# A change to a kernel

A Trainium2 kernel in Tile. Each change is traced through the code before it is run; then its result is given, and at the end why.

## The inputs

From the reference program:

~~~python
D_MODEL = 1024
BATCH = 1
SEQ = 1024
DEPTH = 1
N_META = 16
D_MIX = D_MODEL
EPS = 1e-6
DIFF_HEADS = 4
DIFF_QK_DIM = 64
DIFF_V_DIM = 2 * DIFF_QK_DIM
DIFF_WIDTH = DIFF_HEADS * DIFF_V_DIM
ATTN_BLOCK = 128
REL_BUCKETS = 32
REL_MAX_DIST = 128
HGRN_HEADS = 4
HGRN_EXPAND = 128
HGRN_WIDTH = D_MIX - DIFF_WIDTH
HGRN_HEAD_V = HGRN_WIDTH // HGRN_HEADS
HGRN_KDIM = HGRN_HEADS * HGRN_EXPAND
HGRN_CHUNK = 16
COL_SIZES = [DIFF_HEADS * 2 * DIFF_QK_DIM,
             DIFF_HEADS * 2 * DIFF_QK_DIM,
             DIFF_WIDTH,
             HGRN_KDIM,
             HGRN_KDIM,
             HGRN_WIDTH,
             HGRN_WIDTH]
IN_COLS = sum(COL_SIZES)
SPLITS = [int(s) for s in np.cumsum(COL_SIZES)[:-1]]
D_FF = 2816
CONV_WIDTH = 3
kernel_name = "hymba_diffattn_hgrn2_convffn_layer"
_drawn_inputs = setup_inputs
def setup_inputs(seed: int = 0) -> dict:
    key = jax.random.key(seed)
    ks = jax.random.split(key, 17)
    f32 = jnp.float32
    def nrm(k, shape, s):
        return jax.random.normal(k, shape, f32) * s
    def gain(k, shape):
        return 1.0 + 0.02 * jax.random.normal(k, shape, f32)
    return {
        "x": nrm(ks[0], (BATCH, SEQ, D_MODEL), 1.0),
        "meta_tokens": nrm(ks[1], (N_META, D_MODEL), 1.0),
        "rel_bias_table": nrm(ks[2], (REL_BUCKETS, DIFF_HEADS), 0.5),
        "hgrn_lb_logits": nrm(ks[3], (DEPTH + 1, HGRN_KDIM), 0.1),
        "ln_mix_pre": gain(ks[4], (DEPTH, D_MODEL)),
        "ln_mix_post": gain(ks[5], (DEPTH, D_MODEL)),
        "w_in": nrm(ks[6], (DEPTH, D_MODEL, IN_COLS), D_MODEL ** -0.5),
        "diff_lambda": nrm(ks[7], (DEPTH, 4, DIFF_QK_DIM), 0.1),
        "diff_subln": gain(ks[8], (DEPTH, DIFF_V_DIM)),
        "hgrn_gnorm": gain(ks[9], (DEPTH, HGRN_HEAD_V)),
        "w_out": nrm(ks[10], (DEPTH, D_MIX, D_MODEL), D_MIX ** -0.5),
        "ln_ffn_pre": gain(ks[11], (DEPTH, D_MODEL)),
        "ln_ffn_post": gain(ks[12], (DEPTH, D_MODEL)),
        "w_ffn_up": nrm(ks[13], (DEPTH, D_MODEL, 2 * D_FF), D_MODEL ** -0.5),
        "ffn_conv_w": nrm(ks[14], (DEPTH, CONV_WIDTH, 2 * D_FF), CONV_WIDTH ** -0.5),
        "ffn_conv_b": nrm(ks[15], (DEPTH, 2 * D_FF), 0.01),
        "w_ffn_down": nrm(ks[16], (DEPTH, D_FF, D_MODEL), D_FF ** -0.5),
    }
def setup_inputs(seed=0):
    import zlib
    import numpy as np
    out = dict(_drawn_inputs(seed))
    spreads = {}
    factors = {'ln_mix_post': 3.299,
     'diff_subln': 4.154,
     'hgrn_gnorm': 5.17,
     'ln_ffn_pre': 3.39,
     'ln_ffn_post': 4.999,
     'ffn_conv_b': 6.939}
    for name, (base, spread) in spreads.items():
        noise = np.random.default_rng([zlib.crc32(name.encode()), seed]).standard_normal(out[name].shape)
        drawn = base * np.exp(spread * noise) if base else spread * noise
        out[name] = __import__('jax').numpy.asarray(drawn.astype(out[name].dtype))
    for name, factor in factors.items():
        out[name] = (out[name] * factor).astype(out[name].dtype)
    return out
~~~

## The kernel

This version passes the check below. Parts that the changes do not touch are left out, as marked.

~~~python
import math
from contextlib import ExitStack
import concourse.bass as bass
import concourse.tile as tile
from concourse import mybir
from concourse._compat import with_exitstack
from concourse.masks import make_identity
F32 = mybir.dt.float32
F32R = mybir.dt.float32r
I32 = mybir.dt.int32
AF = mybir.ActivationFunctionType
ALU = mybir.AluOpType
AX = mybir.AxisListType
PSUM = bass.MemoryType.PSUM
P = 128
META = 16
SEQ = 1024
L = META + SEQ
D = 1024
KD = D // P
DFF = 2816
NF = DFF // P
HEADS = 4
NBLK = 9
EPS = 1e-6
BIG = 9.0e18
NEG = -3.0e38
GROUPS = [(0, 3), (3, 6), (6, 9)]
WIN = [(0, 342), (342, 342), (684, 340)]
AT = SEQ + 2
KORD = [4, 5, 6, 7, 0, 1, 2, 3]
def start(i):
    return 0 if i == 0 else META + P * (i - 1)
def rows(i):
    return META if i == 0 else P
def interleave(dense, sides, fill):
    sides = list(sides)
    live = True
    def feed(budget):
        nonlocal live
        while live and budget > 0:
            c = next(dense, False)
            if c is False:
                live = False
            elif c is None:
                return
            else:
                budget -= c
    while sides:
        for s in list(sides):
            if next(s, False) is False:
                sides.remove(s)
            feed(fill)
    feed(1e12)
@with_exitstack
def layer_kernel(ctx: ExitStack, tc: tile.TileContext, x, meta, table, lbl, gpre, gpost, win,
                 lamv, subln, gnorm, wout, gfpre, gfpost, wup, cw, cb, wdown, onehot, masks, out):
    nc = tc.nc
    V, A, G, T, SY = nc.vector, nc.scalar, nc.gpsimd, nc.tensor, nc.sync
    dump = globals().get("_DUMP")
    def pool(name, bufs, side="left", space=None):
        kw = {"side": side} if space is None else {"space": space}
        cm = tc.tile_pool(name=name, bufs=bufs, reuse_waits="tile", **kw)
        return cm, cm.__enter__()
    def close(*cms):
        for cm in cms:
            cm.__exit__(None, None, None)
    A.preload_act_table_set("natural_log_exp_and_others")
    ctx.enter_context(tc.manual_schedule(engines={mybir.EngineType.PE}))
    c_cm, cp = pool("const", 1)
    w_cm, wp = pool("weights", 1, "right")
    d_cm, dp = pool("scratch", 1, space=bass.MemoryType.DRAM)
    p_cm, pp = pool("ps", 2, space=PSUM)
    def const(shape, name, dt=F32):
        return cp.tile(shape, dt, tag=name, name=name)
# ... lines 76 to 91 left out
    hsc = dp.tile([SEQ, D], F32, tag="hsc", name="hsc")
    rsc = dp.tile([HEADS, P * 384], F32, tag="rsc", name="rsc")
    def ps_in(name):
        return pp.tile([P, 512], F32, tag="ip", name=name)
    def ps_m(name):
        return pp.tile([P, 512], F32, tag="m", name=name)
    def ps_s(name):
        return pp.tile([P, 2, 512], F32, tag="S", name=name)
    def split(hi, lo, raw, eng=None):
        A.copy(hi, raw)
        (eng or G).tensor_tensor(lo, raw, hi.bitcast(F32), op=ALU.subtract)
    def load_split(src, name, where=None, bufs=4):
        raw = wp.tile([P, 512], F32, tag="wr", name=f"wr_{name}", bufs=3)
        hi = (where or wp).tile([P, 512], F32R, tag="wh", name=f"wh_{name}", bufs=bufs)
        lo = (where or wp).tile([P, 512], F32R, tag="wl", name=f"wl_{name}", bufs=bufs)
        SY.dma_start(raw, src)
        split(hi, lo, raw)
        return hi, lo
    def rstd_of(dst, ss, n):
        A.activation(dst, ss, AF.Ln, bias=eps[: dst.shape[0]], scale=1.0 / n)
        A.activation(dst, dst, AF.Exp, scale=-0.5)
    mx_cm, mxp = pool("mix", 1)
    mixT = mxp.tile([P, 8, L], F32, tag="mixT", name="mixT")
    at_cm, atp = pool("at", 1)
    ahi = atp.tile([P, KD, L], F32R, tag="ahi", name="ahi")
    alo = atp.tile([P, KD, L], F32R, tag="alo", name="alo")
    h_cm, hp = pool("hgrn", 1, "right")
    z_cm, zp = pool("pre", 2, "right")
    def load_m(m, name, where=None, bufs=4):
        return [load_split(win[m][:, 512 * c: 512 * (c + 1)], f"{name}_{c}", where, bufs) for c in range(2)]
    def proj_group(g, parts, name, evac):
        b0, b1 = GROUPS[g]
        t0, t1 = start(b0), start(b1 - 1) + P
        n = t1 - t0
        pt = ps_in(f"pi_{name}_{g}")
        cost = max(115.0, 0.42 * n)
        for k in range(KD):
            hi, lo = parts[k // 4]
            s = slice(P * (k % 4), P * (k % 4 + 1))
            T.matmul(pt[:, :n], hi[:, s], ahi[:, k, t0:t1], start=(k == 0), stop=False)
            yield cost
            T.matmul(pt[:, :n], hi[:, s], alo[:, k, t0:t1], start=False, stop=False)
            yield cost
            T.matmul(pt[:, :n], lo[:, s], ahi[:, k, t0:t1], start=False, stop=(k == KD - 1))
            if k == KD - 1:
                evac(g, b0, b1, t0, t1, pt[:, :n])
            yield cost
    gb = zp.tile([P, D], F32, tag="gb", name="gb", bufs=1)
    first = {}
    def pre_block(i):
        r = rows(i)
        xt = zp.tile([P, D], F32, tag="xt", name=f"xt{i}", bufs=3)
        SY.dma_start(xt[:r], meta if i == 0 else x[P * (i - 1): P * i, :])
        if i == 0:
            SY.dma_start(gb, gpre.to_broadcast([P, D]))
        xs = zp.tile([P, D], F32, tag="xs", name=f"xs{i}")
        ss = zp.tile([P, 1], F32, tag="ss", name=f"ss{i}")
        A.activation(xs[:r], xt[:r], AF.Square, accum_out=ss[:r])
        rstd_of(ss[:r], ss[:r], D)
        V.scalar_tensor_tensor(xs[:r], xt[:r], ss[:r], gb[:r], ALU.mult, ALU.mult)
        for half in range(2):
            pt = ps_m(f"px{i}_{half}")
            for j in range(4):
                k = 4 * half + j
                T.transpose(pt[:, j * r:(j + 1) * r], xs[:r, P * k: P * (k + 1)], ident[:r, :r])
            pv = pt[:, : 4 * r].rearrange("p (k t) -> p k t", k=4)
            s = slice(start(i), start(i) + r)
            ks = slice(4 * half, 4 * half + 4)
            A.copy(ahi[:, ks, s], pv)
            V.tensor_tensor(alo[:, ks, s], pv, ahi[:, ks, s].bitcast(F32), op=ALU.subtract)
            yield
    def smalls():
        SY.dma_start(mask, masks)
        lg = zp.tile([P, 2, HEADS], F32, tag="lg", name="lg", bufs=1)
        SY.dma_start(lg, lbl)
        SY.dma_start(sub8, subln)
        V.tensor_scalar(sub8, sub8, 0.8, None, ALU.mult)
        SY.dma_start(gn, gnorm)
        SY.dma_start(cwt, cw)
        SY.dma_start(cbt, cb)
        lmx = zp.tile([P, HEADS], F32, tag="lmx", name="lmx", bufs=1)
        V.tensor_tensor(lmx, lg[:, 0], lg[:, 1], op=ALU.max)
        for l in range(2):
            V.tensor_tensor(lg[:, l], lg[:, l], lmx, op=ALU.subtract)
        A.activation(lg, lg, AF.Exp)
        V.tensor_tensor(lmx, lg[:, 0], lg[:, 1], op=ALU.add)
        V.reciprocal(lmx, lmx)
        V.tensor_tensor(lb, lg[:, 0], lmx, op=ALU.mult)
        V.tensor_scalar(omlb, lb, -1.0, 1.0, ALU.mult, ALU.add)
    def bias_tables():
        lv = zp.tile([P, 4, 64], F32, tag="lv", name="lv", bufs=1)
        SY.dma_start(lv, lamv.to_broadcast([P, 256]))
        le = zp.tile([P, 2], F32, tag="le", name="le", bufs=1)
        for l in range(2):
            V.tensor_tensor(lv[:, 2 * l], lv[:, 2 * l], lv[:, 2 * l + 1], op=ALU.mult)
            V.reduce_sum(le[:, l:l + 1], lv[:, 2 * l], axis=AX.X)
        A.activation(le, le, AF.Exp)
        V.tensor_tensor(nlam, le[:, 1:2], le[:, 0:1], op=ALU.subtract)
        V.tensor_scalar(nlam, nlam, -(0.8 - 0.6 * math.exp(0.0)), None, ALU.add)
        oh = zp.tile([32, 384], F32, tag="oh", name="oh", bufs=1)
        SY.dma_start(oh, onehot)
        tb = zp.tile([32, HEADS], F32, tag="tb", name="tb", bufs=1)
        SY.dma_start(tb, table)
        tbb = zp.tile([32, HEADS, P], F32, tag="tbb", name="tbb", bufs=1)
        V.tensor_copy(tbb, tb.rearrange("b (h o) -> b h o", o=1).to_broadcast([32, HEADS, P]))
        for h in range(HEADS):
            pt = ps_m(f"pb{h}")
            T.matmul(pt[:, :384], tbb[:, h], oh, start=True, stop=True)
            rb = zp.tile([P, 384], F32, tag="rb", name=f"rb{h}", bufs=1)
            V.tensor_copy(rb, pt[:, :384])
            V.tensor_scalar(rb[:, :256], rb[:, :256], rb[:, 0:1], None, ALU.subtract)
            G.memset(rb[:, 256:], NEG)
            SY.dma_start(rsc[h].rearrange("(p c) -> p c", p=P), rb)
            yield
    def to_nat(dst, srcT, b0, b1, name):
        pt = ps_m(f"pn_{name}")
        j0 = b0
        if b0 == 0:
            T.transpose(pt[:META, 256:384], srcT[:, :META], ident)
            A.copy(dst[:META, 0], pt[:META, 256:384])
            j0 = 1
        off = start(j0) - start(b0)
        n = b1 - j0
        for j in range(n):
            T.transpose(pt[:, P * j: P * (j + 1)], srcT[:, off + P * j: off + P * (j + 1)], ident)
        A.copy(dst[:, j0:b1], pt[:, : P * n].rearrange("p (j c) -> p j c", c=P))
    def sigmoid(dst, e, src):
        A.activation(e, src, AF.Exp, scale=-1.0)
        V.tensor_scalar(e, e, BIG, None, ALU.min)
        A.activation(e, e, AF.Ln, bias=one)
        A.activation(dst, e, AF.Exp, scale=-1.0)
    late = []
    def hgrn_in(h):
        t = {
            "f": hp.tile([P, L], F32, tag="f", name=f"f{h}"),
            "kr": hp.tile([P, L], F32, tag="kr", name=f"kr{h}"),
            "vn": hp.tile([P, NBLK, P], F32, tag="vn", name=f"vn{h}"),
            "qf": mixT[:, 4 + h],
            "gate": mixT[:, h],
            "h": h,
        }
        def sg(nm):
            return hp.tile([P, 384], F32, tag="sg", name=f"sg_{nm}", bufs=2)
        def ev_f(g, b0, b1, t0, t1, pt):
            fs = t["f"][:, t0:t1]
            sigmoid(fs, sg(f"f{h}_{g}")[:, : t1 - t0], pt)
            V.tensor_scalar(fs, fs, omlb[:, h:h + 1], lb[:, h:h + 1], ALU.mult, ALU.add)
            V.tensor_scalar(t["kr"][:, t0:t1], fs, -1.0, 1.0, ALU.mult, ALU.add)
        def ev_q(g, b0, b1, t0, t1, pt):
            A.mul(t["qf"][:, t0:t1], pt, 128 ** -0.5)
        def ev_i(g, b0, b1, t0, t1, pt):
            ht = hp.tile([P, 384], F32, tag="ht", name=f"ht{h}_{g}", bufs=3)
            V.tensor_copy(ht[:, : t1 - t0], pt)
            late.append((t["vn"], ht, b0, b1, f"vh{h}_{g}"))
        def ev_g(g, b0, b1, t0, t1, pt):
            s = sg(f"g{h}_{g}")[:, : t1 - t0]
            V.tensor_copy(t["gate"][:, t0:t1], pt)
            sigmoid(s, s, pt)
            V.tensor_tensor(t["gate"][:, t0:t1], t["gate"][:, t0:t1], s, op=ALU.mult)
        return t, [(16 + h, f"hf{h}", ev_f), (12 + h, f"hq{h}", ev_q), (20 + h, f"hi{h}", ev_i), (24 + h, f"hg{h}", ev_g)]
    def flush():
        while late:
            to_nat(*late.pop(0))
    def hgrn_unit(t, u, sh):
        h = t["h"]
        f, kr, vn, qf, gate = t["f"], t["kr"], t["vn"], t["qf"], t["gate"]
        b0, b1 = [(0, 1), (1, 3), (3, 6), (6, 9)][u]
        n = b1 - b0
        C = rows(b0)
        t0, t1 = start(b0), start(b0) + n * C
        N = n * C
        levels = int(math.log2(C))
        krv, qfv = kr[:, t0:t1], qf[:, t0:t1]
        nm = f"{h}_{u}"
        am = hp.tile([P, 3, P], F32, tag="am", name=f"am{nm}", bufs=2)
# ... lines 267 to 274 left out
        tt = hp.tile([P, 384], F32, tag="tt", name=f"tt{nm}", bufs=2)
# ... lines 276 to 300 left out
        kn = hp.tile([P, 3, P], F32, tag="ht", name=f"kn{nm}", bufs=3)
# ... lines 302 to 309 left out
        for c in range(nn):
            T.matmul(pu[:, c * P:(c + 1) * P], kn[:C, c], vn[:C, b0 + c], start=True, stop=True)
        states = [sh["state"]]
        for c in range(nn):
            ns = hp.tile([P, P], F32, tag="st", name=f"st{nm}_{c}", bufs=5)
            if states[-1] is None:
                V.tensor_copy(ns, pu[:, c * P:(c + 1) * P])
            else:
                V.scalar_tensor_tensor(ns, states[-1], prev[:, c:c + 1], pu[:, c * P:(c + 1) * P], ALU.mult, ALU.add)
            states.append(ns)
        sh["state"] = states[nn]
        sh["done"] = u + 1
        yield 1
        po = ps_s(f"po{nm}")[:, 0]
        for c in range(n):
            cs = slice(c * C, (c + 1) * C)
            T.matmul(po[:, cs], vn[:C, b0 + c], am[:C, c, :C], start=True, stop=(states[c] is None))
            if states[c] is not None:
                T.matmul(po[:, cs], states[c], qfv[:, cs], start=False, stop=True)
        yield from normed(mixT[:, 4 + h, t0:t1], po[:, :N], N, gn, nm, gate[:, t0:t1])
    def normed(dst, src, N, gain, nm, gate=None):
        sq = hp.tile([P, 384], F32, tag="sq", name=f"sq{nm}", bufs=1)
        A.activation(sq[:, :N], src, AF.Square)
        yield 1
        pss = ps_m(f"ss{nm}")
        T.matmul(pss[:, :N], ones, sq[:, :N], start=True, stop=True)
        rs = hp.tile([P, 384], F32, tag="rs", name=f"rs{nm}", bufs=1)
        rstd_of(rs[:, :N], pss[:, :N], 128.0)
        V.scalar_tensor_tensor(dst, src, gain, rs[:, :N], ALU.mult, ALU.mult)
        if gate is not None:
            V.tensor_tensor(dst, dst, gate, op=ALU.mult)
        yield 1
    def hgrn_workers(t):
        sh = {"done": 0, "state": None}
        def work(us):
            for u in us:
                yield from hgrn_unit(t, u, sh)
        return [work([0, 2]), work([1, 3])]
    def attn_in(h):
        qs = [ap_.tile([P, L], F32R, tag=f"q{m}", name=f"q{m}_{h}") for m in range(2)]
        ks = [ap_.tile([P, L], F32R, tag=f"k{m}", name=f"k{m}_{h}") for m in range(2)]
        kl = ap_.tile([P, L], F32R, tag="kl", name=f"kl{h}")
        vn = ap_.tile([P, NBLK, P], F32, tag="avn", name=f"avn{h}")
        rr = ap_.tile([P, 256], F32, tag="rr", name=f"rr{h}")
        SY.dma_start(rr, rsc[h][127:127 + P * 383].rearrange("(p c) -> p c", c=383)[:, :256])
        own = [slice(0, 64), slice(64, 128)]
        oth = [slice(64, 128), slice(0, 64)]
        def ev_q(g, b0, b1, t0, t1, pt):
            for m in range(2):
                A.mul(qs[m][own[m], t0:t1], pt[own[m]], 0.125)
                V.scalar_tensor_tensor(qs[m][oth[m], t0:t1], pt[own[m]], 0.125, qs[m][own[m], t0:t1].bitcast(F32), ALU.mult, ALU.subtract)
        def ev_k(g, b0, b1, t0, t1, pt):
            for m in range(2):
                A.copy(ks[m][own[m], t0:t1], pt[own[m]])
                V.tensor_tensor(kl[own[m], t0:t1], pt[own[m]], ks[m][own[m], t0:t1].bitcast(F32), op=ALU.subtract)
                V.tensor_copy(ks[m][oth[m], t0:t1], ks[m][own[m], t0:t1].bitcast(F32))
        def ev_v(g, b0, b1, t0, t1, pt):
            vt = ap_.tile([P, 384], F32, tag="vt", name=f"vt{h}_{g}", bufs=1)
            A.copy(vt[:, : t1 - t0], pt)
            late.append((vn, vt, b0, b1, f"va{h}_{g}"))
        return (qs, ks, kl, vn, rr), [(h, f"dq{h}", ev_q), (4 + h, f"dk{h}", ev_k), (8 + h, f"dv{h}", ev_v)]
    def attn(h, tens, done=None):
        qs, ks, kl, vn, rr = tens
        pend = {}
        def scores(i):
            r = rows(i)
            q0 = start(i)
            W = q0 + r
            nm = f"{h}_{i}"
            pb = ap_.tile([P, 2, L], F32, tag="pb", name=f"pb{nm}", bufs=2)
            st = ap_.tile([P, 12], F32, tag="st", name=f"ast{nm}", bufs=3)
            pend[i] = pb
            nearw = min(256, W)
            j0 = P if i == 0 else 256 - nearw
            def qk_mm(dst, m, c0, n):
                ms = slice(64 * m, 64 * m + 64)
                T.matmul(dst, qs[m][:, q0:q0 + r], ks[m][:, c0:c0 + n], start=True, stop=False)
                T.matmul(dst, qs[m][ms, q0:q0 + r], kl[ms, c0:c0 + n], start=False, stop=True)
            nmx, sm, rc = st[:r, 0:2], st[:r, 2:4], st[:r, 4:6]
            if W <= 512:
                S = ps_s(f"S{nm}")
                for m in range(2):
                    qk_mm(S[:r, m, :W], m, 0, W)
                near = S[:r, :, W - nearw:W]
                V.tensor_tensor(near, near, rr[:r, j0:j0 + nearw].rearrange("p (o c) -> p o c", o=1).to_broadcast([r, 2, nearw]), op=ALU.add)
                V.tensor_reduce(nmx, S[:r, :, :W], axis=AX.X, op=ALU.max, negate=True)
                for m in range(2):
                    A.activation(pb[:r, m, :W], S[:r, m, :W], AF.Exp, bias=nmx[:, m:m + 1], accum_out=sm[:, m:m + 1])
            else:
                for m in range(2):
                    S = ps_s(f"S{nm}_{m}")
                    hw = (W if W <= 912 else 528) // 2
                    for p_ in range(2):
                        qk_mm(S[:r, p_, :hw], m, p_ * hw, hw)
                    mx = nmx[:, m:m + 1]
                    if W <= 912:
                        near = S[:r, 1, hw - 256:hw]
                        V.tensor_tensor(near, near, rr[:r], op=ALU.add)
                        V.tensor_reduce(mx, S[:r, :, :hw], axis=AX.XY, op=ALU.max, negate=True)
                        A.activation(pb[:r, m, :W].rearrange("p (a c) -> p a c", a=2), S[:r, :, :hw], AF.Exp, bias=mx, accum_out=sm[:, m:m + 1])
                    else:
                        E = ps_m(f"E{nm}_{m}")
                        qk_mm(E[:r], m, 528, 512)
                        V.tensor_tensor(E[:r, 256:], E[:r, 256:], rr[:r], op=ALU.add)
                        ex = st[:r, 6 + 2 * m:8 + 2 * m]
                        V.tensor_reduce(ex[:, 0:1], S[:r, :, :hw], axis=AX.XY, op=ALU.max, negate=True)
                        V.tensor_reduce(ex[:, 1:2], E[:r], axis=AX.X, op=ALU.max, negate=True)
                        V.tensor_tensor(mx, ex[:, 0:1], ex[:, 1:2], op=ALU.min)
                        A.activation(pb[:r, m, :528].rearrange("p (a c) -> p a c", a=2), S[:r, :, :hw], AF.Exp, bias=mx, accum_out=ex[:, 0:1])
                        A.activation(pb[:r, m, 528:W], E[:r], AF.Exp, bias=mx, accum_out=ex[:, 1:2])
                        V.tensor_tensor(sm[:, m:m + 1], ex[:, 0:1], ex[:, 1:2], op=ALU.add)
                    if m == 0:
                        yield 1
            V.reciprocal(rc, sm)
            V.tensor_tensor(rc[:, 1:2], rc[:, 1:2], nlam[:r], op=ALU.mult)
            V.tensor_scalar(pb[:r, 0, :W], pb[:r, 0, :W], rc[:, 0:1], None, ALU.mult)
            V.scalar_tensor_tensor(pb[:r, 0, :W], pb[:r, 1, :W], rc[:, 1:2], pb[:r, 0, :W], ALU.mult, ALU.add)
            yield 1
        def values(i):
            r = rows(i)
            q0 = start(i)
            W = q0 + r
# ... lines 432 to 435 left out
            for pi, blks in enumerate(pieces):
                pt = ps_m(f"pt{nm}_{pi}")
                b = rows(blks[0])
                nb = len(blks)
                if pi:
                    at = ap_.tile([P, 512], F32, tag="at", name=f"at{nm}_{pi}", bufs=2)
                else:
                    at = ap_.tile([META, P], F32, tag="at0", name=f"at{nm}", bufs=2)
                for jj, j in enumerate(blks):
                    T.transpose(pt[:b, jj * r:(jj + 1) * r], pb[:r, 0, start(j):start(j) + b], ident[:r, :r])
                (V.tensor_copy if pi % 2 else A.copy)(at[:b, : nb * r], pt[:b, : nb * r])
                ats.append(at)
                if pi or i == 0:
                    yield 1
            po = ps_m(f"pa{nm}")
            for pi, blks in enumerate(pieces):
                b = rows(blks[0])
                for jj, j in enumerate(blks):
                    T.matmul(po[:, :r], vn[:b, j], ats[pi][:b, jj * r:(jj + 1) * r], start=(j == 0), stop=(j == i))
            A.copy(mixT[:, h, q0:W], po[:, :r])
            if done is not None or i % 3 == 2:
                t0 = q0 if done is not None else start(i - 2)
                yield from normed(mixT[:, h, t0:W], mixT[:, h, t0:W], W - t0, sub8, f"a{nm}")
                if done is not None:
                    done.add(i)
            else:
                yield 1
        yield from scores(0)
        for i in range(NBLK):
            if i + 1 < NBLK:
                yield from scores(i + 1)
            yield from values(i)
    def dense(tiles, preload=None):
        parts = preload
        for idx, (m, name, evac) in enumerate(tiles):
            if parts is None:
                parts = load_m(m, name)
            nxt = load_m(tiles[idx + 1][0], tiles[idx + 1][1]) if idx + 1 < len(tiles) else None
            for g in range(3):
                for step, c in enumerate(proj_group(g, parts, name, evac)):
                    if step == 8:
                        flush()
                    yield c
            parts = nxt
        flush()
    t_h, tiles = hgrn_in(0)
    for i in range(3):
        for _ in pre_block(i):
            pass
        if i == 0:
            parts = [load_m(tiles[0][0], tiles[0][1])]
    parts.append(load_m(tiles[1][0], tiles[1][1]))
    smalls()
    parts.append(load_m(tiles[2][0], tiles[2][1], zp))
    parts.append(load_m(tiles[3][0], tiles[3][1], zp))
    def head0(g):
        for j, (m, name, evac) in enumerate(tiles):
            yield from proj_group(g, parts[j], name, evac)
            flush()
    def pre_blocks(bs):
        for i in bs:
            yield from pre_block(i)
    interleave(head0(0), [pre_blocks([3, 4, 5])], 1900)
    interleave(head0(1), [pre_blocks([6, 7, 8])], 2600)
    interleave(head0(2), [bias_tables()], 2600)
    close(z_cm)
    at_p_cm, ap_ = pool("attn", 1, "right")
    y0 = wo = None
    finished = set()
    for h in range(HEADS):
        t_a, tiles_a = attn_in(h)
        interleave(dense(tiles_a), hgrn_workers(t_h), 620)
        if h < HEADS - 1:
            t_n, tiles_h = hgrn_in(h + 1)
            interleave(dense(tiles_h), [attn(h, t_a)], 1050)
            t_h = t_n
    close(at_cm)
    wo_cm, wop = pool("wo", 8)
    y_cm, yp = pool("y0", 1)
    ma_cm, map_ = pool("mixsplit", 2)
    y0 = yp.tile([P, NBLK, 512], F32, tag="y0", name="y0")
    ssy = yp.tile([P, NBLK, 4], F32, tag="ssy", name="ssy")
    def load_wo(n):
        res = []
        for k in KORD:
            raw = wp.tile([P, 512], F32, tag="wr", name=f"wor{n}_{k}", bufs=3)
            SY.dma_start(raw, wout[P * k: P * (k + 1), 512 * n: 512 * (n + 1)])
            hi = wop.tile([P, 512], F32R, tag="woh", name=f"woh{n}_{k}")
            lo = wop.tile([P, 512], F32R, tag="wol", name=f"wol{n}_{k}")
            split(hi, lo, raw, V if n and k % 2 else G)
            res.append((k, hi, lo))
        return res
    def tok(i):
        return (2, 14) if i == 0 else (P, start(i))
    def out_half(n, i, half, py, wo):
        r, t0 = tok(i)
        mh = map_.tile([P, 4, P], F32R, tag="mh", name=f"mh{n}_{i}_{half}")
        ml = map_.tile([P, 4, P], F32R, tag="ml", name=f"ml{n}_{i}_{half}")
        k0 = wo[4 * half][0]
        src = mixT[:, k0:k0 + 4, t0:t0 + r]
        A.copy(mh[:, :, :r], src)
        V.tensor_tensor(ml[:, :, :r], src, mh[:, :, :r].bitcast(F32), op=ALU.subtract)
        for j in range(4):
            k, hi, lo = wo[4 * half + j]
            T.matmul(py[:r], mh[:, j, :r], hi, start=(half + j == 0), stop=False)
            yield 216
            T.matmul(py[:r], mh[:, j, :r], lo, start=False, stop=False)
            yield 216
            T.matmul(py[:r], ml[:, j, :r], hi, start=False, stop=(half == 1 and j == 3))
            yield 216
    def out_first():
        wo = load_wo(0)
        pys = {}
        for i in range(NBLK + 1):
            if i < NBLK:
                pys[i] = ps_in(f"py0_{i}")
                yield from out_half(0, i, 0, pys[i], wo)
            if i:
                p = i - 1
                while p not in finished:
                    yield None
                r = tok(p)[0]
                py = pys.pop(p)
                yield from out_half(0, p, 1, py, wo)
                V.tensor_copy(y0[:r, p], py[:r])
                jk = map_.tile([P, 512], F32, tag="jk", name=f"jk{p}", bufs=1)
                A.activation(jk[:r], py[:r], AF.Square, accum_out=ssy[:r, p, 0:1])
    interleave(out_first(), [attn(HEADS - 1, t_a, finished)], 1100)
    close(at_p_cm, h_cm)
    if dump:
        dump(nc, "mixT", mixT)
    a_cm, a2p = pool("a2", 1, "right")
    bhi = a2p.tile([P, KD, AT], F32R, tag="bhi", name="bhi")
    blo = a2p.tile([P, KD, AT], F32R, tag="blo", name="blo")
    b_cm, bp = pool("p2b", 2, "right")
    q_cm, qp = pool("p2", 2, "right")
    gpo = qp.tile([P, D], F32, tag="gpo", name="gpo", bufs=1)
    SY.dma_start(gpo, gpost.to_broadcast([P, D]))
    gfb = qp.tile([P, D], F32, tag="gfb", name="gfb", bufs=1)
    SY.dma_start(gfb, gfpre.to_broadcast([P, D]))
    wo = load_wo(1)
    a2t = {}
    def post(i, py):
        r, t0 = tok(i)
        xh = qp.tile([P, D], F32, tag="xh", name=f"xh{i}")
        SY.dma_start(xh[:r], meta[14:16, :] if i == 0 else x[P * (i - 1): P * i, :])
        a2 = bp.tile([P, D], F32, tag="a2", name=f"a2_{i}", bufs=1)
        tmp = qp.tile([P, 512], F32, tag="tmp", name=f"tmp{i}", bufs=1)
        s1, s2 = ssy[:r, i, 1:2], ssy[:r, i, 2:3]
        A.activation(tmp[:r], py[:r], AF.Square, accum_out=s1)
        V.tensor_tensor(s1, s1, ssy[:r, i, 0:1], op=ALU.add)
        rstd_of(s1, s1, D)
        V.scalar_tensor_tensor(y0[:r, i], y0[:r, i], s1, gpo[:r, :512], ALU.mult, ALU.mult)
        V.scalar_tensor_tensor(tmp[:r], py[:r], s1, gpo[:r, 512:], ALU.mult, ALU.mult)
        G.tensor_tensor(xh[:r, :512], xh[:r, :512], y0[:r, i], op=ALU.add)
        V.tensor_tensor(xh[:r, 512:], xh[:r, 512:], tmp[:r], op=ALU.add)
        if i:
            SY.dma_start(hsc[P * (i - 1): P * i, :], xh)
        A.activation(a2[:r], xh[:r], AF.Square, accum_out=s2)
        rstd_of(s2, s2, D)
        V.scalar_tensor_tensor(a2[:r], xh[:r], s2, gfb[:r], ALU.mult, ALU.mult)
        a2t[i] = a2
    def trans(i):
        r, t0 = tok(i)
        a2 = a2t.pop(i)
        cs = slice(t0 - 14, t0 - 14 + r)
        for half in range(2):
            pt = ps_m(f"pa2_{i}_{half}")
            for j in range(4):
                k = 4 * half + j
                T.transpose(pt[:, j * r:(j + 1) * r], a2[:r, P * k: P * (k + 1)], ident[:r, :r])
            pv = pt[:, : 4 * r].rearrange("p (k t) -> p k t", k=4)
            ks = slice(4 * half, 4 * half + 4)
            A.copy(bhi[:, ks, cs], pv)
            V.tensor_tensor(blo[:, ks, cs], pv, bhi[:, ks, cs].bitcast(F32), op=ALU.subtract)
    def load_up(m):
        return [load_split(wup[m][:, 512 * c: 512 * (c + 1)], f"u{m}_{c}") for c in range(2)]
    for i in range(NBLK):
        py = ps_in(f"py1_{i}")
        if i == NBLK - 1:
            nxt = load_up(0)
        for half in range(2):
            for _ in out_half(1, i, half, py, wo):
                pass
            if half == 0 and i >= 2:
                trans(i - 2)
        post(i, py)
    close(q_cm, ma_cm, y_cm, wo_cm, mx_cm)
    g_cm, gpool = pool("g", NF)
    s_cm, sp = pool("gsplit", 2)
    v_cm, cv = pool("conv", 2)
    gt = {}
    def up_win(ft, side, w, parts, pt):
        m = ft + NF * side
        o0, n = WIN[w]
        for k in range(KD):
            hi, lo = parts[k // 4]
            s = slice(P * (k % 4), P * (k % 4 + 1))
            bs = slice(o0, o0 + n + 2)
            T.matmul(pt[:, :n + 2], hi[:, s], bhi[:, k, bs], start=(k == 0), stop=False)
            T.matmul(pt[:, :n + 2], hi[:, s], blo[:, k, bs], start=False, stop=False)
            T.matmul(pt[:, :n + 2], lo[:, s], bhi[:, k, bs], start=False, stop=(k == KD - 1))
        c = cv.tile([P, 344], F32, tag=f"c{side}", name=f"c{m}_{w}", bufs=2 if side else 3)
        c = c[:, :n]
        gs = gt[ft][:, o0:o0 + n]
        A.activation(c, pt[:, 2:n + 2], AF.Identity, bias=cbt[:, m:m + 1], scale=cwt[:, m, 2:3])
        V.scalar_tensor_tensor(c, pt[:, 1:n + 1], cwt[:, m, 1:2], c, ALU.mult, ALU.add)
        V.scalar_tensor_tensor(c, pt[:, 0:n], cwt[:, m, 0:1], c, ALU.mult, ALU.add)
        if side == 0:
# ... lines 645 to 647 left out
    def gtile(ft):
        gt[ft] = gpool.tile([P, SEQ], F32, tag="g", name=f"g{ft}")
    gtile(0)
    first = [nxt, load_up(NF)]
# ... lines 652 to 658 left out
    def ps_b(name):
        return p3.tile([P, 512], F32, tag="b", name=name)
# ... lines 661 to 674 left out
    f_cm, fp = pool("fin", 2, "right")
    yd = fp.tile([P, 8, 512], F32, tag="yd", name="yd", bufs=1)
    ssd = fp.tile([P, 8, 2], F32, tag="ssd", name="ssd", bufs=1)
    gfo = fp.tile([P, D], F32, tag="gfo", name="gfo", bufs=1)
    SY.dma_start(gfo, gfpost.to_broadcast([P, D]))
    TAIL = 3
    for n in range(2):
        py = [ps_b(f"pd{n}_{m}") for m in range(8)]
        def load(k):
            wh, wl = load_split(wdown[P * k: P * (k + 1), 512 * n: 512 * (n + 1)], f"d{n}_{k}")
            gh, gl = [], []
            for half in range(2):
                where, kw = (fp, {"bufs": 2 * TAIL}) if k >= NF - TAIL else (sp, {})
                a = where.tile([P, 512], F32R, tag="gh", name=f"gh{n}_{k}_{half}", **kw)
                b = where.tile([P, 512], F32R, tag="gl", name=f"gl{n}_{k}_{half}", **kw)
                src = gt[k][:, 512 * half: 512 * (half + 1)]
                A.copy(a, src)
                V.tensor_tensor(b, src, a.bitcast(F32), op=ALU.subtract)
                gh.append(a)
                gl.append(b)
            return wh, wl, gh, gl
        def mms(m, k, ld):
            wh, wl, gh, gl = ld
            s = slice(P * (m % 4), P * (m % 4 + 1))
            T.matmul(py[m], gh[m // 4][:, s], wh, start=(k == 0), stop=False)
            T.matmul(py[m], gh[m // 4][:, s], wl, start=False, stop=False)
            T.matmul(py[m], gl[m // 4][:, s], wh, start=False, stop=(k == NF - 1))
        lds = {0: load(0)}
        for k in range(NF - TAIL):
            lds[k + 1] = load(k + 1)
            if n == 0 and k == 2:
                tc.keep_in_program_order(A.preload_act_table_set("natural_log_exp_and_others"))
            for m in range(8):
                mms(m, k, lds[k])
        for k in range(NF - TAIL + 1, NF):
            lds[k] = load(k)
        for m in range(8):
            for k in range(NF - TAIL, NF):
                mms(m, k, lds[k])
            s_ = ssd[:, m, n:n + 1]
            sq = fp.tile([P, 512], F32, tag="sq", name=f"fsq{n}_{m}")
            A.activation(sq, py[m], AF.Square, accum_out=s_)
            if n == 0:
                V.tensor_tensor(yd[:, m], py[m], gfo[:, :512], op=ALU.mult)
                continue
            hh = fp.tile([P, D], F32, tag="hh", name=f"hh{m}", bufs=3)
            SY.dma_start(hh, hsc[P * m: P * (m + 1), :])
            V.tensor_tensor(s_, s_, ssd[:, m, 0:1], op=ALU.add)
            rstd_of(s_, s_, D)
            A.mul(yd[:, m], yd[:, m], s_)
            G.tensor_tensor(hh[:, :512], hh[:, :512], yd[:, m], op=ALU.add)
            tmp = fp.tile([P, 512], F32, tag="tmp", name=f"ft{n}_{m}")
            V.scalar_tensor_tensor(tmp, py[m], s_, gfo[:, 512:], ALU.mult, ALU.mult)
            V.tensor_tensor(hh[:, 512:], hh[:, 512:], tmp, op=ALU.add)
            SY.dma_start(out[P * m: P * (m + 1), :], hh)
    close(f_cm, s_cm, g_cm, p3_cm, d_cm, w_cm, c_cm)
_NAMES = ["x", "meta", "table", "lbl", "gpre", "gpost", "win", "lamv", "subln", "gnorm", "wout",
          "gfpre", "gfpost", "wup", "cw", "cb", "wdown", "onehot", "masks"]
def _arrays(inputs):
    import numpy as np
    def c(a):
        return np.ascontiguousarray(a)
# ... lines 737 to 771 left out
def kernel(**inputs):
# ... lines 773 to 777 left out
    feed, args = {}, []
    for name in _NAMES:
        a = arrays[name]
        feed[f"in_{name}_dram"] = a
        args.append(nc.dram_tensor(f"in_{name}_dram", a.shape, mybir.dt.from_np(a.dtype), kind="ExternalInput").ap())
    args.append(nc.dram_tensor("out_0_dram", (SEQ, D), F32, kind="ExternalOutput").ap())
# ... lines 784 to 788 left out
~~~

## The check

Each version is built for the chip and then run in the instruction-level simulator with its race detector on. The run must end, and the outputs must be finite and agree with the reference within bounds. A version can fail by a data race, a semaphore race, a deadlock, NaN or inf, wrong values, a read of memory that it has not written, or a refusal by the build. The simulator fills memory that was never written with NaN and refuses most reads of bytes that still belong to an earlier tile. Tile gives a tile its slot at its first write; tiles of one tag take their slots in the order in which the code first writes them, while other ready work may be reordered; a deadlock over slots is found when the kernel is built.

## Change 1, to the kernel above

~~~diff
--- before.py
+++ after.py
@@ -28,12 +28,11 @@
 GROUPS = [(0, 3), (3, 6), (6, 9)]
 WIN = [(0, 342), (342, 342), (684, 340)]
 AT = SEQ + 2
-KORD = [4, 5, 6, 7, 0, 1, 2, 3]
 def start(i):
     return 0 if i == 0 else META + P * (i - 1)
 def rows(i):
     return META if i == 0 else P
-def interleave(dense, sides, fill):
+def interleave(dense, sides, fill, lead=0):
     sides = list(sides)
     live = True
     def feed(budget):
@@ -46,6 +45,7 @@
                 return
             else:
                 budget -= c
+    feed(lead)
     while sides:
         for s in list(sides):
             if next(s, False) is False:
@@ -115,7 +115,7 @@
     at_cm, atp = pool("at", 1)
     ahi = atp.tile([P, KD, L], F32R, tag="ahi", name="ahi")
     alo = atp.tile([P, KD, L], F32R, tag="alo", name="alo")
-    h_cm, hp = pool("hgrn", 1, "right")
+    at_p_cm, ap_ = pool("attn", 1, "right")
     z_cm, zp = pool("pre", 2, "right")
     def load_m(m, name, where=None, bufs=4):
         return [load_split(win[m][:, 512 * c: 512 * (c + 1)], f"{name}_{c}", where, bufs) for c in range(2)]
@@ -137,13 +137,13 @@
                 evac(g, b0, b1, t0, t1, pt[:, :n])
             yield cost
     gb = zp.tile([P, D], F32, tag="gb", name="gb", bufs=1)
-    first = {}
+    xts = {}
+    def load_x(i):
+        xts[i] = zp.tile([P, D], F32, tag="xt", name=f"xt{i}", bufs=3)
+        SY.dma_start(xts[i][: rows(i)], meta if i == 0 else x[P * (i - 1): P * i, :])
     def pre_block(i):
         r = rows(i)
-        xt = zp.tile([P, D], F32, tag="xt", name=f"xt{i}", bufs=3)
-        SY.dma_start(xt[:r], meta if i == 0 else x[P * (i - 1): P * i, :])
-        if i == 0:
-            SY.dma_start(gb, gpre.to_broadcast([P, D]))
+        xt = xts.pop(i)
         xs = zp.tile([P, D], F32, tag="xs", name=f"xs{i}")
         ss = zp.tile([P, 1], F32, tag="ss", name=f"ss{i}")
         A.activation(xs[:r], xt[:r], AF.Square, accum_out=ss[:r])
@@ -227,7 +227,7 @@
             "kr": hp.tile([P, L], F32, tag="kr", name=f"kr{h}"),
             "vn": hp.tile([P, NBLK, P], F32, tag="vn", name=f"vn{h}"),
             "qf": mixT[:, 4 + h],
-            "gate": mixT[:, h],
+            "gate": hp.tile([P, L], F32, tag="gate", name=f"gate{h}"),
             "h": h,
         }
         def sg(nm):
@@ -327,23 +327,26 @@
             if states[c] is not None:
                 T.matmul(po[:, cs], states[c], qfv[:, cs], start=False, stop=True)
         yield from normed(mixT[:, 4 + h, t0:t1], po[:, :N], N, gn, nm, gate[:, t0:t1])
-    def normed(dst, src, N, gain, nm, gate=None):
-        sq = hp.tile([P, 384], F32, tag="sq", name=f"sq{nm}", bufs=1)
+    def normed(dst, src, N, gain, nm, gate=None, where=None):
+        where = where or hp
+        sq = where.tile([P, 384], F32, tag="sq", name=f"sq{nm}", bufs=1)
         A.activation(sq[:, :N], src, AF.Square)
         yield 1
         pss = ps_m(f"ss{nm}")
         T.matmul(pss[:, :N], ones, sq[:, :N], start=True, stop=True)
-        rs = hp.tile([P, 384], F32, tag="rs", name=f"rs{nm}", bufs=1)
+        rs = where.tile([P, 384], F32, tag="rs", name=f"rs{nm}", bufs=1)
         rstd_of(rs[:, :N], pss[:, :N], 128.0)
         V.scalar_tensor_tensor(dst, src, gain, rs[:, :N], ALU.mult, ALU.mult)
         if gate is not None:
             V.tensor_tensor(dst, dst, gate, op=ALU.mult)
         yield 1
-    def hgrn_workers(t):
+    def hgrn_workers(t, done=None):
         sh = {"done": 0, "state": None}
         def work(us):
             for u in us:
                 yield from hgrn_unit(t, u, sh)
+                if done is not None:
+                    done.update(range(*[(0, 1), (1, 3), (3, 6), (6, 9)][u]))
         return [work([0, 2]), work([1, 3])]
     def attn_in(h):
         qs = [ap_.tile([P, L], F32R, tag=f"q{m}", name=f"q{m}_{h}") for m in range(2)]
@@ -368,7 +371,7 @@
             A.copy(vt[:, : t1 - t0], pt)
             late.append((vn, vt, b0, b1, f"va{h}_{g}"))
         return (qs, ks, kl, vn, rr), [(h, f"dq{h}", ev_q), (4 + h, f"dk{h}", ev_k), (8 + h, f"dv{h}", ev_v)]
-    def attn(h, tens, done=None):
+    def attn(h, tens):
         qs, ks, kl, vn, rr = tens
         pend = {}
         def scores(i):
@@ -453,13 +456,10 @@
                 for jj, j in enumerate(blks):
                     T.matmul(po[:, :r], vn[:b, j], ats[pi][:b, jj * r:(jj + 1) * r], start=(j == 0), stop=(j == i))
             A.copy(mixT[:, h, q0:W], po[:, :r])
-            if done is not None or i % 3 == 2:
-                t0 = q0 if done is not None else start(i - 2)
+            yield 1
+            if i % 3 == 2:
+                t0 = start(i - 2)
                 yield from normed(mixT[:, h, t0:W], mixT[:, h, t0:W], W - t0, sub8, f"a{nm}")
-                if done is not None:
-                    done.add(i)
-            else:
-                yield 1
         yield from scores(0)
         for i in range(NBLK):
             if i + 1 < NBLK:
@@ -478,90 +478,104 @@
                     yield c
             parts = nxt
         flush()
-    t_h, tiles = hgrn_in(0)
-    for i in range(3):
+    t_a, tiles = attn_in(0)
+    parts = []
+    load_x(1)
+    SY.dma_start(gb, gpre.to_broadcast([P, D]))
+    load_x(2)
+    load_x(0)
+    parts.append(load_m(tiles[0][0], tiles[0][1]))
+    for i in (1, 2, 0):
         for _ in pre_block(i):
             pass
-        if i == 0:
-            parts = [load_m(tiles[0][0], tiles[0][1])]
-    parts.append(load_m(tiles[1][0], tiles[1][1]))
+        load_x(i + 3 if i else 3)
+        if i == 1:
+            parts.append(load_m(tiles[1][0], tiles[1][1]))
+    third = [ap_.tile([P, 4, 512], F32R, tag="pb", name=f"w3{c}", bufs=2) for c in range(2)]
+    parts.append([])
+    for c in range(2):
+        raw = wp.tile([P, 512], F32, tag="wr", name=f"wr3_{c}", bufs=3)
+        SY.dma_start(raw, win[tiles[2][0]][:, 512 * c: 512 * (c + 1)])
+        split(third[c][:, 0], third[c][:, 1], raw)
+        parts[2].append((third[c][:, 0], third[c][:, 1]))
     smalls()
-    parts.append(load_m(tiles[2][0], tiles[2][1], zp))
-    parts.append(load_m(tiles[3][0], tiles[3][1], zp))
     def head0(g):
         for j, (m, name, evac) in enumerate(tiles):
             yield from proj_group(g, parts[j], name, evac)
             flush()
     def pre_blocks(bs):
         for i in bs:
+            if i in (6, 7, 8) or i == 3:
+                pass
             yield from pre_block(i)
-    interleave(head0(0), [pre_blocks([3, 4, 5])], 1900)
-    interleave(head0(1), [pre_blocks([6, 7, 8])], 2600)
+            if i + 3 < NBLK and i + 3 > 5:
+                load_x(i + 3)
+    interleave(head0(0), [pre_blocks([3, 4, 5])], 1200, 2600)
+    interleave(head0(1), [pre_blocks([6, 7, 8])], 1800, 1800)
     interleave(head0(2), [bias_tables()], 2600)
     close(z_cm)
-    at_p_cm, ap_ = pool("attn", 1, "right")
-    y0 = wo = None
+    h_cm, hp = pool("hgrn", 1, "right")
     finished = set()
     for h in range(HEADS):
-        t_a, tiles_a = attn_in(h)
-        interleave(dense(tiles_a), hgrn_workers(t_h), 620)
+        t_h, tiles_h = hgrn_in(h)
+        interleave(dense(tiles_h), [attn(h, t_a)], 1050)
         if h < HEADS - 1:
-            t_n, tiles_h = hgrn_in(h + 1)
-            interleave(dense(tiles_h), [attn(h, t_a)], 1050)
-            t_h = t_n
+            t_a, tiles_a = attn_in(h + 1)
+            interleave(dense(tiles_a), hgrn_workers(t_h), 620)
     close(at_cm)
-    wo_cm, wop = pool("wo", 8)
+    wo_cm, wop = pool("wo", 9)
     y_cm, yp = pool("y0", 1)
     ma_cm, map_ = pool("mixsplit", 2)
     y0 = yp.tile([P, NBLK, 512], F32, tag="y0", name="y0")
     ssy = yp.tile([P, NBLK, 4], F32, tag="ssy", name="ssy")
     def load_wo(n):
         res = []
-        for k in KORD:
+        for k in range(KD):
             raw = wp.tile([P, 512], F32, tag="wr", name=f"wor{n}_{k}", bufs=3)
             SY.dma_start(raw, wout[P * k: P * (k + 1), 512 * n: 512 * (n + 1)])
             hi = wop.tile([P, 512], F32R, tag="woh", name=f"woh{n}_{k}")
             lo = wop.tile([P, 512], F32R, tag="wol", name=f"wol{n}_{k}")
             split(hi, lo, raw, V if n and k % 2 else G)
-            res.append((k, hi, lo))
+            res.append((hi, lo))
         return res
     def tok(i):
         return (2, 14) if i == 0 else (P, start(i))
-    def out_half(n, i, half, py, wo):
+    def out_part(n, i, k0, k1, py, wo, first, last, eng):
         r, t0 = tok(i)
-        mh = map_.tile([P, 4, P], F32R, tag="mh", name=f"mh{n}_{i}_{half}")
-        ml = map_.tile([P, 4, P], F32R, tag="ml", name=f"ml{n}_{i}_{half}")
-        k0 = wo[4 * half][0]
-        src = mixT[:, k0:k0 + 4, t0:t0 + r]
-        A.copy(mh[:, :, :r], src)
-        V.tensor_tensor(ml[:, :, :r], src, mh[:, :, :r].bitcast(F32), op=ALU.subtract)
-        for j in range(4):
-            k, hi, lo = wo[4 * half + j]
-            T.matmul(py[:r], mh[:, j, :r], hi, start=(half + j == 0), stop=False)
+        mh = map_.tile([P, 4, P], F32R, tag="mh", name=f"mh{n}_{i}_{k0}")
+        ml = map_.tile([P, 4, P], F32R, tag="ml", name=f"ml{n}_{i}_{k0}")
+        src = mixT[:, k0:k1, t0:t0 + r]
+        A.copy(mh[:, : k1 - k0, :r], src)
+        eng.tensor_tensor(ml[:, : k1 - k0, :r], src, mh[:, : k1 - k0, :r].bitcast(F32), op=ALU.subtract)
+        for k in range(k0, k1):
+            hi, lo = wo[k]
+            j = k - k0
+            T.matmul(py[:r], mh[:, j, :r], hi, start=(first and j == 0), stop=False)
             yield 216
             T.matmul(py[:r], mh[:, j, :r], lo, start=False, stop=False)
             yield 216
-            T.matmul(py[:r], ml[:, j, :r], hi, start=False, stop=(half == 1 and j == 3))
+            T.matmul(py[:r], ml[:, j, :r], hi, start=False, stop=(last and k == k1 - 1))
             yield 216
+    wo0 = load_wo(0)
+    def out_last(p):
+        r = tok(p)[0]
+        py = ps_in(f"pz{p}")
+        yield from out_part(0, p, 7, 8, py, wo0, True, True, V)
+        V.tensor_tensor(y0[:r, p], y0[:r, p], py[:r], op=ALU.add)
+        A.activation(py[:r], y0[:r, p], AF.Square, accum_out=ssy[:r, p, 0:1])
     def out_first():
-        wo = load_wo(0)
-        pys = {}
-        for i in range(NBLK + 1):
-            if i < NBLK:
-                pys[i] = ps_in(f"py0_{i}")
-                yield from out_half(0, i, 0, pys[i], wo)
-            if i:
-                p = i - 1
-                while p not in finished:
-                    yield None
-                r = tok(p)[0]
-                py = pys.pop(p)
-                yield from out_half(0, p, 1, py, wo)
-                V.tensor_copy(y0[:r, p], py[:r])
-                jk = map_.tile([P, 512], F32, tag="jk", name=f"jk{p}", bufs=1)
-                A.activation(jk[:r], py[:r], AF.Square, accum_out=ssy[:r, p, 0:1])
-    interleave(out_first(), [attn(HEADS - 1, t_a, finished)], 1100)
-    close(at_p_cm, h_cm)
+        for i in range(NBLK):
+            py = ps_in(f"py0_{i}")
+            yield from out_part(0, i, 0, 4, py, wo0, True, False, V)
+            yield from out_part(0, i, 4, 7, py, wo0, False, True, V)
+            A.copy(y0[: tok(i)[0], i], py[: tok(i)[0]])
+        for p in range(6):
+            while p not in finished:
+                yield None
+            yield from out_last(p)
+    interleave(out_first(), hgrn_workers(t_h, finished), 800)
+    wo = load_wo(1)
+    close(h_cm, at_p_cm)
     if dump:
         dump(nc, "mixT", mixT)
     a_cm, a2p = pool("a2", 1, "right")
@@ -573,7 +587,6 @@
     SY.dma_start(gpo, gpost.to_broadcast([P, D]))
     gfb = qp.tile([P, D], F32, tag="gfb", name="gfb", bufs=1)
     SY.dma_start(gfb, gfpre.to_broadcast([P, D]))
-    wo = load_wo(1)
     a2t = {}
     def post(i, py):
         r, t0 = tok(i)
@@ -615,11 +628,14 @@
         if i == NBLK - 1:
             nxt = load_up(0)
         for half in range(2):
-            for _ in out_half(1, i, half, py, wo):
+            for _ in out_part(1, i, 4 * half, 4 * half + 4, py, wo, half == 0, half == 1, V if half else G):
                 pass
             if half == 0 and i >= 2:
                 trans(i - 2)
         post(i, py)
+        if i < 3:
+            for _ in out_last(6 + i):
+                pass
     close(q_cm, ma_cm, y_cm, wo_cm, mx_cm)
     g_cm, gpool = pool("g", NF)
     s_cm, sp = pool("gsplit", 2)
@@ -700,6 +716,10 @@
             T.matmul(py[m], gh[m // 4][:, s], wl, start=False, stop=False)
             T.matmul(py[m], gl[m // 4][:, s], wh, start=False, stop=(k == NF - 1))
         lds = {0: load(0)}
+        hhs = {}
+        if n == 1:
+            for m in range(8):
+                hhs[m] = fp.tile([P, D], F32, tag="hh", name=f"hh{m}", bufs=6)
         for k in range(NF - TAIL):
             lds[k + 1] = load(k + 1)
             if n == 0 and k == 2:
@@ -708,6 +728,8 @@
                 mms(m, k, lds[k])
         for k in range(NF - TAIL + 1, NF):
             lds[k] = load(k)
+        for m in hhs:
+            SY.dma_start(hhs[m], hsc[P * m: P * (m + 1), :])
         for m in range(8):
             for k in range(NF - TAIL, NF):
                 mms(m, k, lds[k])
@@ -717,8 +739,7 @@
             if n == 0:
                 V.tensor_tensor(yd[:, m], py[m], gfo[:, :512], op=ALU.mult)
                 continue
-            hh = fp.tile([P, D], F32, tag="hh", name=f"hh{m}", bufs=3)
-            SY.dma_start(hh, hsc[P * m: P * (m + 1), :])
+            hh = hhs.pop(m)
             V.tensor_tensor(s_, s_, ssd[:, m, 0:1], op=ALU.add)
             rstd_of(s_, s_, D)
             A.mul(yd[:, m], yd[:, m], s_)
~~~

### Trace

**Step 1. Hunks in order.**
- `KORD` goes; `interleave` gains `lead` and calls `feed(lead)` first.
- Pool `attn` now opens where `hgrn` did; `hgrn` opens after `close(z_cm)`.
- `load_x` fills `xts` (tag "xt", 3 slots); `pre_block` pops from it.
- `gate` becomes an `hp` tile (4160 bytes per partition).
- `normed` gets `where`; `hgrn_workers` gets `done`; `attn` loses `done` and yields before `normed`.
- The prologue calls `attn_in(0)` first. Block order is 1, 2, 0. The third weight goes to tag "pb" tiles.
- The head loop is attn(h) under the hgrn projections, then hgrn(h) under the next attention projections.
- `wo` has 9 slots. `out_part` and `out_last` replace `out_half`; k = 7 is added separately, blocks 6 to 8 of it inside the `post` loop.
- In the tail, "hh" tiles (6 slots) are made and loaded early.

**Step 2. `interleave`.** With `lead=0`, `feed(0)` does nothing because `budget > 0` is false. With 2600, head 0's projections for group 0 start before `pre_block(3)`. Group 0 needs columns 0 to 272, which blocks 0, 1 and 2 fill in the `for i in (1, 2, 0)` loop. Group 1 needs blocks 3 to 5, and the previous `interleave` drains its sides before it returns. This closes.

**Step 3. The xt slots.** First writes run 1, 2, 0, 4, 5, 3, 6, 7, 8. `load_x(i + 3 if i else 3)` gives 4, 5, 3, and `pre_blocks` gives 6 after 3, 7 after 4 and 8 after 5. Could xt6 wait on a block that is itself stuck behind it? Its slot comes from a tile whose reader is block 3 or 4, and those readers need only xt3 or xt4, whose DMAs are issued earlier. `gb` is loaded before block 1 reads it. No cycle.

**Step 4. The third weight.** `third[c]` is [P, 4, 512], 8192 bytes, in a tag whose later tile is [P, 2, 1040], 8320 bytes. Halves 0 and 1 are written by `split(third[c][:, 0], third[c][:, 1], raw)`, and only those are read by `proj_group`. The later `pb0_0` waits until head 0's matmuls release them. Four wh slots hold the first two weights. Closed.

**Step 5. What `attn_in(0)` emits at its new place.** Its body is unchanged:
`rr = ap_.tile([P, 256], F32, tag="rr", name=f"rr{h}")`
`SY.dma_start(rr, rsc[h][127:127 + P * 383].rearrange("(p c) -> p c", c=383)[:, :256])`
This is not deferred. `attn_in` is a plain function, not a generator, so the DMA is emitted at the call. Only `ev_q`, `ev_k` and `ev_v` are deferred.

Who writes `rsc[0]`? The printed writer is in `bias_tables`: `SY.dma_start(rsc[h].rearrange("(p c) -> p c", p=P), rb)`. That runs only in `interleave(head0(2), [bias_tables()], 2600)`, after both other interleaves. Before the change, `attn_in(0)` ran after that line, so the read followed the write. Now the call `t_a, tiles = attn_in(0)` is the first statement of the prologue.

Could Tile order the read after the write? Dependencies follow traced accesses, so a read traced first gives the later write a write-after-read dependency; the write is pushed behind the read. Could lines 76 to 91 have written `rsc`? They stand before `rsc = dp.tile(...)`, so no. Between that definition and the call, the printed statements contain no write of `rsc`.

By element for h = 0: row p reads 127 + 383p to 127 + 383p + 255, all inside 49152 (last: 127 + 48641 + 255 = 49023). The whole span is unwritten scratch. Is it reloaded? `rr` for head 0 has no other writer. In `scores(0)`, `V.tensor_tensor(near, near, rr[:r, ...])` would add those bytes to the scores. The read itself is already invalid: a scratch tile with no first write has neither contents nor a slot.

**Step 6. Other heads' rr.** `attn_in(h + 1)` for heads 1 to 3 runs inside the head loop, after `bias_tables` has ended. Those reads are sound; only head 0 is affected.

**Step 7. The gate and head order.** Attention h now writes `mixT[:, h]` before hgrn h uses its gate, so a gate kept there would clash; the `hp` tile avoids that. hgrn q stays in `mixT[:, 4 + h]`. `hp` is bound before `hgrn_in(0)` and before `normed` is called. Pool exits `close(h_cm, at_p_cm)` match the new order. The space sum during the heads cannot be formed, because parts of `hgrn_unit` and the constants are left out; the printed tiles come close to the 208 KiB figure of the Trainium skill's SBUF page, so it stays unsettled.

**Step 8. The split output projection.** After the loop `mixT[:, 0:7]` is final, since attention 0 to 3 and hgrn 0 to 2 are done. `out_first` reads k 0 to 6, starting at k = 0 and stopping at k = 6. `out_last` starts and stops its own group on k = 7. For p < 6 it waits on `finished`, which units 0 (block 0), 1 (1, 2) and 2 (3 to 5) fill. Blocks 6 to 8 are done by trips 0 to 2 of the `post` loop, before `post(6)` reads `ssy`. The Square writes fp32 to PSUM, which ScalarE may do.

**Step 9. Nine `wo` slots.** wo0 takes eight; woh1_0 takes the ninth; woh1_1 to woh1_7 take those of woh0_0 to woh0_6, released after `out_first`. woh0_7 stays for `out_last(8)`. The count is exact and holds. The GpSimd subtract in `out_part` has only SBUF operands, as the PSUM rule requires.

**Step 10. Tail.** "hh" has eight tiles over six slots. hh6 is first written only once hh0 is released by its output DMA. Those output DMAs are traced after all eight loads, but on the SY queue the scheduler may order them as they become ready, and hh0's chain needs no hh6. The sq tag has its own slots. No printed line shows a cycle, though an in-order SY queue makes this the second most delicate place.

**Step 11. Weighing.** Step 5 holds on every schedule: head 0's bias DMA reads `rsc[0]` before any write, and Tile preserves that order. It is among the first transfers, so it is met before the tail or any output. The forecast is a read of never-written memory. A build refusal over the unallocated scratch tile, or NaN reported downstream, is the lesser alternative.

Verdict before the run: it reads memory that it has not written, or goes out of bounds (chance of passing: 4 in 100).

### Result

The version produced NaN or inf.

~~~text
NonfiniteError: rsc_89 has 32768 nan elements, 100%
~~~

## Trying a fix

Step 5 already finds this fault. The 32768 elements of rsc_89 are the [P, 256] read for rr0, 128 rows of 256, and 100% NaN matches its unwritten rsc[0]. The load must follow bias_tables; the start of attn places it there for every head.

~~~diff
--- before.py
+++ after.py
@@ -355,5 +355,4 @@
         vn = ap_.tile([P, NBLK, P], F32, tag="avn", name=f"avn{h}")
         rr = ap_.tile([P, 256], F32, tag="rr", name=f"rr{h}")
-        SY.dma_start(rr, rsc[h][127:127 + P * 383].rearrange("(p c) -> p c", c=383)[:, :256])
         own = [slice(0, 64), slice(64, 128)]
         oth = [slice(64, 128), slice(0, 64)]
@@ -374,4 +373,5 @@
     def attn(h, tens):
         qs, ks, kl, vn, rr = tens
+        SY.dma_start(rr, rsc[h][127:127 + P * 383].rearrange("(p c) -> p c", c=383)[:, :256])
         pend = {}
         def scores(i):
~~~

The body of attn(0) first runs in the head loop, after bias_tables has written all four rows of rsc, so Tile orders the load after the write and before the first use in scores(0). Tiles, tags and space stay the same, and rr of a later head waits for the earlier head's uses. The NaN stopped the run early, so a fault in the split projection or the tail may still be hidden; their recounted order favours a pass. Chance of passing: 84 in 100.

The patched version passed the check.

The pass confirms that this load was the fault and that no hidden second fault fails the check; the patched version was not run on a chip. The patch cures the fault and keeps change 1. It gives up the load's early place in `attn_in`, ahead of the attention projections, for heads 1 to 3 as well. Loading `rr` for head 0 alone after `interleave(head0(2), [bias_tables()], 2600)` would keep theirs.

## Why change 1 failed

The deciding rule, that Tile takes dependencies from traced accesses, comes from the description of Tile's behaviour: a read traced before the only write is never ordered after it. The failing line also stands in the kernel before change 1, where `attn_in(0)` ran in the head loop, after `bias_tables` had ended. A chip would be harmed too (not run): the code would add whatever the scratch held to head 0's scores.

The trace in hindsight. The forecast was right about the read and its cause; the check reports it as NaN at the read of `rsc` itself, while step 11 named NaN only as "reported downstream" and as the lesser alternative. Step 5 decided it, with the plain-function call ahead of `bias_tables`. False in step 5: "has neither contents nor a slot". The run reached the read of `rsc_89`, so the tile had a place, filled with NaN; "the unallocated scratch tile" in step 11 repeats that error. Step 7's "come close to the 208 KiB figure" is given without a sum but holds: the printed tiles of `mix`, `at`, `attn`, `hgrn` and `weights` add up to 208784 bytes per partition, about 204 KiB, before the left-out ones. The patched version keeps the space use of step 7, the nine `wo` slots and the eight `hh` tiles over six slots, so its pass settles those doubts for the simulator and build only.

To carry over. When a change moves a setup call earlier, list the DMAs and other instructions that the plain function issues at the call, apart from its deferred closures and generators, and check that each tile they read, DRAM scratch included, is written earlier in program order.
